# A change to a kernel

A Trainium2 kernel in Tile for eight cores. Each change is traced through the code before it is run; then its result is given, and at the end why.

## The inputs

From the reference program:

~~~python
D_MODEL = 1024
BATCH = 1
SEQ = 256
DEPTH = 2
N_A_LAYERS = DEPTH // 2
N_B_LAYERS = DEPTH - N_A_LAYERS
N_DENSE_LAYERS = (DEPTH + 1) // 2
N_MOE_LAYERS = DEPTH // 2
A_HEADS = 8
A_HEAD_DIM = D_MODEL // A_HEADS
A_WIDTH = A_HEADS * A_HEAD_DIM
A_CHUNK = 32
B_HEADS = 16
B_KV_HEADS = 4
B_GROUP = B_HEADS // B_KV_HEADS
B_HEAD_DIM = D_MODEL // B_HEADS
CMP_BLOCK = 32
CMP_STRIDE = 16
CMP_HIDDEN = 256
SEL_BLOCK = 32
N_SELECT = 8
WINDOW = 512
Q_BLOCK = 64
N_BRANCH = 3
D_FF = 2816
N_EXPERTS = 8
TOP_K = 2
D_FF_EXPERT = 3584
NORM_EPS = 1e-6
SEL_BIG = 1e9
TINY = 1e-30
kernel_name = "yoco_hgrn2_nsa_moe_trunk"
_drawn_inputs = setup_float32
def setup_float32(seed: int = 0) -> dict:
    key = jax.random.key(0)
    ks = jax.random.split(key, 25)
    dh = B_HEAD_DIM
    kv_cols = 6 * B_KV_HEADS * dh
    nsa_cols = B_HEADS * dh + N_BRANCH * B_HEADS
    return {
        "x": _normal(ks[0], (BATCH, SEQ, D_MODEL), 1.0),
        "norm_mix": 1.0 + _normal(ks[1], (DEPTH, D_MODEL), 0.02),
        "norm_ffn": 1.0 + _normal(ks[2], (DEPTH, D_MODEL), 0.02),
        "hgrn_w_in": _normal(ks[3], (N_A_LAYERS, D_MODEL, 4 * A_WIDTH), D_MODEL ** -0.5),
        "hgrn_w_out": _normal(ks[4], (N_A_LAYERS, A_WIDTH, D_MODEL), A_WIDTH ** -0.5),
        "hgrn_g_norm": 1.0 + _normal(ks[5], (N_A_LAYERS, A_HEAD_DIM), 0.02),
        "hgrn_lb_logits": _normal(ks[6], (N_A_LAYERS, A_WIDTH), 0.5),
        "kv_norm": 1.0 + _normal(ks[7], (D_MODEL,), 0.02),
        "kv_w": _normal(ks[8], (D_MODEL, kv_cols), D_MODEL ** -0.5),
        "cmp_pos_k": _normal(ks[9], (CMP_BLOCK, dh), 0.1),
        "cmp_w1_k": _normal(ks[10], (CMP_BLOCK * dh, CMP_HIDDEN), (CMP_BLOCK * dh) ** -0.5),
        "cmp_w2_k": _normal(ks[11], (CMP_HIDDEN, dh), CMP_HIDDEN ** -0.5),
        "cmp_pos_v": _normal(ks[12], (CMP_BLOCK, dh), 0.1),
        "cmp_w1_v": _normal(ks[13], (CMP_BLOCK * dh, CMP_HIDDEN), (CMP_BLOCK * dh) ** -0.5),
        "cmp_w2_v": _normal(ks[14], (CMP_HIDDEN, dh), CMP_HIDDEN ** -0.5),
        "k_norm": 1.0 + _normal(ks[15], (N_BRANCH, dh), 0.02),
        "nsa_w_in": _normal(ks[16], (N_B_LAYERS, D_MODEL, nsa_cols), D_MODEL ** -0.5),
        "nsa_w_out": _normal(ks[17], (N_B_LAYERS, B_HEADS * dh, D_MODEL), (B_HEADS * dh) ** -0.5),
        "nsa_q_norm": 1.0 + _normal(ks[18], (N_B_LAYERS, dh), 0.02),
        "ffn_w_gu": _normal(ks[19], (N_DENSE_LAYERS, D_MODEL, 2 * D_FF), D_MODEL ** -0.5),
        "ffn_w_down": _normal(ks[20], (N_DENSE_LAYERS, D_FF, D_MODEL), D_FF ** -0.5),
        "moe_router": _normal(ks[21], (N_MOE_LAYERS, D_MODEL, N_EXPERTS), D_MODEL ** -0.5),
        "moe_w_gu": _normal(ks[22], (N_MOE_LAYERS, N_EXPERTS, D_MODEL, 2 * D_FF_EXPERT), D_MODEL ** -0.5),
        "moe_w_down": _normal(ks[23], (N_MOE_LAYERS, N_EXPERTS, D_FF_EXPERT, D_MODEL), D_FF_EXPERT ** -0.5),
    }
def setup_float32(seed=0):
    import zlib
    import numpy as np
    out = dict(_drawn_inputs(seed))
    spreads = {}
    factors = {'hgrn_g_norm': 3.165,
     'kv_norm': 5.166,
     'cmp_pos_k': 5.886,
     'k_norm': 4.073,
     'nsa_q_norm': 8.0,
     'cmp_pos_v': 7.895}
    for name, (base, spread) in spreads.items():
        noise = np.random.default_rng([zlib.crc32(name.encode()), seed]).standard_normal(out[name].shape)
        drawn = base * np.exp(spread * noise) if base else spread * noise
        out[name] = __import__('jax').numpy.asarray(drawn.astype(out[name].dtype))
    for name, factor in factors.items():
        out[name] = (out[name] * factor).astype(out[name].dtype)
    return out
def setup_inputs():
    return {k: jnp.asarray(v).astype(jnp.bfloat16) for k, v in setup_float32(0).items()}
~~~

## The kernel

This version passes the check below. Parts that the changes do not touch are left out, as marked.

~~~python
import numpy as np
import concourse.bass as bass
import concourse.tile as tile
from concourse import mybir
F32 = mybir.dt.float32
F16 = mybir.dt.float16
BF = mybir.dt.bfloat16
AF = mybir.ActivationFunctionType
ALU = mybir.AluOpType
AX = mybir.AxisListType
G8 = [list(range(8))]
EPS = 1e-6
LEVELS = [64, 32, 16, 8, 4, 2, 1]
GU = 14336
DN = 8192
SZ = {F32: 4, F16: 2, BF: 2}
def input_shard_spec():
    a = ("core_a", "core_b", "hbm")
    return {
        "hgrn_w_out": (None, None, a),
        "nsa_w_out": (None, None, a),
        "ffn_w_down": (None, a, None),
        "moe_w_down": (None, None, a, None),
    }
def scan_consts():
    u = np.arange(128)[:, None]
    t = np.arange(128)[None, :]
# ... lines 28 to 39 left out
def kernel(tc, ins, outs, dbg=None):
    nc = tc.nc
    I = {k: v for k, v in ins.items()}
# ... lines 43 to 47 left out
    DEPTH = 4
# ... lines 49 to 70 left out
    c_sl = nc.inline_tensor(np.tile(sl, (1, 128, 1)), name="c_sl")
# ... lines 72 to 74 left out
    mm = nc.tensor.matmul
    tr = nc.tensor.transpose
    V, A, P = nc.vector, nc.scalar, nc.gpsimd
    tbl = {"pre": None, "since": []}
    def nosync(a, b):
        tc.add_manual_dep(a.ins, b.ins.name, mybir.DependencyInfo(mybir.DependencyClass.NoSync, mybir.DependencyReason.DATA), reason="table set order")
    def act(o, i, f, **kw):
        r = A.activation(o, i, f, **kw)
        if f in (AF.Exp, AF.Ln, AF.Silu):
            if tbl["pre"] is not None:
                nosync(r, tbl["pre"])
            tbl["since"].append(r)
        return r
    def table(name):
        p = A.preload_act_table_set(name)
        for r in tbl["since"]:
            nosync(p, r)
        tbl["pre"], tbl["since"] = p, []
    with tc.sbuf_pool(name="cst", bufs=1) as K, tc.sbuf_pool(name="big", bufs=1) as BIG, \
            tc.psum_pool(name="ps", bufs=8) as PS:
        class Region:
            def __init__(self, start):
                self.o = start
            def tile(self, shape, dt, name):
                n = int(np.prod(shape[1:])) * SZ[dt]
                t = BIG.tile(shape, dt, name=name, offset=self.o)
                self.o += (n + 31) // 32 * 32
                return t
# ... lines 103 to 107 left out
        def ps(shape, dt=F32):
            return PS.tile(shape, dt, name="ps")
        def dma(o, i):
            nc.sync.dma_start(out=o, in_=i)
        def grp(l):
            for i, (o, a, b) in enumerate(l):
                mm(o, lhsT=a, rhs=b, start=i == 0, stop=i == len(l) - 1, skip_group_check=True)
        LNEXP, SILU = "natural_log_exp_and_others", "silu_and_others"
        table(LNEXP)
        def adma(o, i):
            nc.scalar.dma_start(out=o, in_=i)
        x = R1.tile([128, 2, 1024], BF, name="x")
        xa = I["x"][0]
        i16 = K.tile([128, 256], F16, name="i16")
        ibf = K.tile([128, 512], BF, name="ibf")
        vec0 = K.tile([8, 128], BF, name="vec0")
        vec1 = K.tile([80, 128], BF, name="vec1")
# ... lines 125 to 130 left out
        id16, bl16 = i16[:, 0:128], i16[:, 128:256]
        idb, on128, on1024, blb = (ibf[:, i * 128:(i + 1) * 128] for i in range(4))
        wh = R1.tile([128, 8, 4, 128], BF, name="wh")
# ... lines 134 to 136 left out
        cm = R1.tile([128, 9, 128], F16, name="cm")
        dma(cm[:], c_m[:, :].rearrange("p (l t) -> p l t", l=9))
        msk = R1.tile([128, 8, 128], F16, name="msk")
        dma(msk[:], c_msk[:, :].rearrange("p (l t) -> p l t", l=8))
        dma(vec1[40:41, :], I["hgrn_g_norm"][0:1, :])
        wo = R1.tile([128, 8, 128], BF, name="wo")
        dma(wo[:], I["hgrn_w_out"][0].rearrange("(k p) f -> p k f", p=128))
        xo = K.tile([128, 2, 128], BF, name="xo")
        dma(xo[:], xa.rearrange("(j p) d -> p j d", p=128)[:, :, bass.ds(pid * 128, 128)])
        dma(vec1[0:8, :], I["norm_ffn"][0].rearrange("(k p) -> k p", p=128))
        wg = R3.tile([128, 8, 2, 352], BF, name="wg")
# ... lines 148 to 158 left out
        wgf = R3.tile([128, 8, 2, 352], F16, name="wgf")
        wd = R3.tile([128, 3, 1024], BF, name="wd")
# ... lines 161 to 163 left out
        kvw = W4.tile([128, 8, 6, 64], BF, name="kvw")
        kvf = W4.tile([128, 8, 4, 2, 64], F16, name="kvf")
        vvf = W4.tile([128, 8, 2, 64], F16, name="vvf")
        w2d = W4.tile([128, 2, 2, 64], BF, name="w2d")
# ... lines 168 to 170 left out
        qw = W4.tile([128, 8, 134], BF, name="qw")
        qf = W4.tile([128, 8, 134], F16, name="qf")
# ... lines 173 to 175 left out
        catt = K.tile([128, 414], F16, name="catt")
        dma(catt[:], c_att[:, :])
        csl = K.tile([128, 2], F32, name="csl")
        dma(csl[:], c_sl[bass.ds(pid, 1), :, :].rearrange("o p n -> p (o n)"))
        cvt = K.tile([128, 2], F32, name="cvt")
        dma(cvt[:], c_vt[:, :])
        w1 = W4.tile([128, 2, 16, 256], BF, name="w1")
        w2 = W4.tile([128, 2, 2, 64], BF, name="w2")
# ... lines 184 to 187 left out
        wno = W4.tile([128, 8, 128], BF, name="wno")
        dma(wno[:], I["nsa_w_out"][0].rearrange("(k p) f -> p k f", p=128))
        rw = K.tile([128, 8], BF, name="rw")
        dma(rw[:], I["moe_router"][0][bass.ds(pid * 128, 128), :])
        gow = K.tile([128, 1], BF, name="gow")
        dma(gow[:], I["norm_ffn"][1][bass.ds(pid * 128, 128)].rearrange("(p o) -> p o", o=1))
        cmo = K.tile([128, 1304], F16, name="cmo")
# ... lines 195 to 197 left out
        def bdma(o, i):
            d = nc.sync.dma_start(out=o, in_=i)
            if len(bulk) >= DEPTH:
                tc.add_manual_dep(d.ins, bulk[-DEPTH].ins.name, mybir.DependencyInfo(mybir.DependencyClass.Sync, mybir.DependencyReason.DATA), reason="bounded prefetch queue")
            bulk.append(d)
        mg, md = [], []
        def load_gu(e):
            t = BIG.tile([128, 8, 2, 448], BF, name=f"mg{e}", offset=e * GU)
            mg.append(t)
            src = I["moe_w_gu"][0, e].rearrange("(k p) (s f) -> p k s f", p=128, s=2)
            for s in range(2):
                for k in range(0, 8, 2):
                    bdma(t[:, k:k + 2, s, :], src[:, k:k + 2, s, bass.ds(pid * 448, 448)])
        def load_dn(e):
            t = BIG.tile([128, 4, 1024], BF, name=f"md{e}", offset=(8 * GU + e * DN) if e < 4 else (e - 4) * DN)
            md.append(t)
            P.memset(t[0:64, 3, :], 0.0)
            ds_ = I["moe_w_down"][0, e]
            for k in range(3):
                bdma(t[:, k, :], ds_[k * 128:(k + 1) * 128, :])
            bdma(t[64:128, 3, :], ds_[384:448, :])
        load_gu(0)
        load_gu(1)
        eps = K.tile([128, 1], F32, name="eps")
        V.memset(eps[:], EPS)
        gf = K.tile([128, 6, 8], F32, name="gf")
        hvf = K.tile([128, 8], F32, name="hvf")
        pos = K.tile([128, 2, 16], BF, name="pos")
        p = ps([128, 8], BF)
        tr(p[:], vec0[:], idb[0:8, 0:8])
        V.tensor_copy(gf[:, 0, :], p[:])
        def rstd(o, i, tmp, scale=1.0):
            act(tmp, i, AF.Ln, bias=eps[:i.shape[0], 0:1], scale=scale)
            act(o, tmp, AF.Exp, scale=-0.5)
        S = R1
        ss = S.tile([128, 2, 2], F32, name="ss")
        r0 = S.tile([128, 2], F32, name="r0")
        junk = S.tile([128, 1024], BF, name="junk")
        xn = S.tile([128, 2, 1024], F16, name="xn")
        xnT = S.tile([128, 8, 256], F16, name="xnT")
# ... lines 238 to 250 left out
        grp([(pB[:, j, :], xnT[:, k, j * 128:(j + 1) * 128], wh[:, k, 1:3, :]) for j in range(2) for k in range(8)])
        grp([(pC[:, s, :], wh[:, k, w, :], xnT[:, k, :]) for s, w in ((0, 0), (1, 3)) for k in range(8)])
        p = ps([128, 80], BF)
        tr(p[:], vec1[:], idb[0:80, 0:80])
# ... lines 255 to 257 left out
        nb = S.tile([128, 1024], F32, name="nb")
        L = S.tile([128, 1024], F32, name="L")
        fv = pB[:, :, 0:128]
        def v3(ap):
            return ap.rearrange("p (a b) -> p a b", a=2)
        act(nb[:, 0:256], pA[:, 0:256], AF.Abs)
# ... lines 264 to 269 left out
        lf = S.tile([128, 2, 128], F32, name="lf")
        logf = S.tile([128, 2, 128], F16, name="logf")
        V.scalar_tensor_tensor(lf[:], fv, 0.0, v3(L[:, 256:512]), ALU.min, ALU.subtract)
        V.tensor_scalar(logf[:], lf[:], -200.0, None, ALU.max)
        kt = S.tile([128, 256], F32, name="kt")
        keyT = S.tile([128, 256], F16, name="keyT")
# ... lines 276 to 278 left out
        sg = S.tile([128, 2, 256], F32, name="sg")
        V.scalar_tensor_tensor(sg[:], pC[:], 0.0, v3(L[:, 512:1024]), ALU.min, ALU.subtract)
        act(sg[:], sg[:], AF.Exp)
        qT = S.tile([128, 256], F16, name="qT")
        gs = S.tile([128, 256], F32, name="gs")
        V.tensor_tensor(qT[:], pC[:, 0, :], sg[:, 0, :], ALU.mult)
        V.scalar_tensor_tensor(gs[:], pC[:, 1, :], hvf[:, 0:1], sg[:, 1, :], ALU.mult, ALU.mult)
        vt_ = S.tile([128, 2, 128], F16, name="vt_")
        V.tensor_copy(vt_[:], pB[:, :, 128:256])
        E = S.tile([128, 2, 8, 128], F16, name="E")
        QL = S.tile([128, 2, 8, 128], F16, name="QL")
        KL = S.tile([128, 2, 8, 128], F16, name="KL")
        for j in range(2):
            for half in range(2):
                p = ps([128, 4, 128])
                if half == 0 and j == 1:
                    grp([(p[:, 0, :], logf[:, j, :], cm[:, 8, :]), (p[:, 1:4, :], logf[:, j, :], cm[:, 1:4, :])])
                else:
                    mm(p[:], lhsT=logf[:, j, :], rhs=cm[:, half * 4:half * 4 + 4, :], start=True, stop=True)
                act(E[:, j, half * 4:half * 4 + 4, :], p[:], AF.Exp)
            tt = slice(j * 128, (j + 1) * 128)
            V.tensor_tensor(QL[:, j], E[:, j], qT[:, tt].unsqueeze(1).to_broadcast([128, 8, 128]), ALU.mult)
            V.tensor_tensor(KL[:, j], E[:, j], keyT[:, tt].unsqueeze(1).to_broadcast([128, 8, 128]), ALU.mult)
        sc = S.tile([128, 2, 8, 128], F16, name="sc")
        sx = S.tile([128, 128], F16, name="sx")
        px = ps([128, 128])
        mm(px[:], lhsT=KL[:, 0, 0, :], rhs=QL[:, 1, 0, :], start=True, stop=True)
        A.copy(sx[:], px[:])
        for j in range(2):
            tt = slice(j * 128, (j + 1) * 128)
            for half in range(2):
                p = ps([128, 4, 128])
                for i in range(4):
                    lv = half * 4 + i
                    if lv < 7:
                        mm(p[:, i, :], lhsT=KL[:, j, 1 + lv, :], rhs=QL[:, j, 1 + lv, :], start=True, stop=True)
                    else:
                        mm(p[:, i, :], lhsT=keyT[:, tt], rhs=qT[:, tt], start=True, stop=True)
                V.tensor_tensor(sc[:, j, half * 4:half * 4 + 4, :], p[:], msk[:, half * 4:half * 4 + 4, :], ALU.mult)
        po = ps([128, 256])
        grp([(po[:, j * 128:(j + 1) * 128], vt_[:, j, :], sc[:, j, lv, :]) for j in range(2) for lv in range(8)] + [(po[:, 128:256], vt_[:, 0, :], sx[:])])
        sqo = S.tile([128, 256], BF, name="sqo")
        act(sqo[:], po[:], AF.Square)
        pm = ps([128, 256])
        mm(pm[:], lhsT=on128, rhs=sqo[:], start=True, stop=True)
        rl = K.tile([128, 256], F32, name="rl")
        rr = S.tile([128, 256], F32, name="rr")
        rstd(rr[:], pm[:], rl[:])
        og = S.tile([128, 256], F32, name="og")
        o16 = S.tile([128, 256], F16, name="o16")
        V.tensor_tensor(og[:], po[:], gs[:], ALU.mult)
        V.tensor_tensor(o16[:], og[:], rr[:], ALU.mult)
        def allgather(src, name, shape=None, dt=F16, pool=None):
            dst = (pool or S).tile(shape or [128, 8, 256], dt, name=name)
            with tc.collective(replica_groups=G8, shared_outs=[dst[:]], sems=1) as cc:
                (r,) = cc.sems
                inc = cc.remote_dma_broadcast_einops(dst[:], src, remote_sem=r, repeat="R p f -> S p R f")
                cc.wait_inc(r, inc, acquire=[dst[:]])
            return dst
# ... lines 338 to 347 left out
        xoT = K.tile([128, 256], F32, name="xoT")
        V.tensor_copy(xoT[:], pxo[:].rearrange("p a b -> p (a b)"))
        def outproj(w, src, resid, n):
            p = ps([128, 256])
            for k in range(8):
                mm(p[:], lhsT=w[:, k, :], rhs=src[:, k, :], start=k == 0, stop=k == 7)
            h16 = K.tile([128, 256], F16, name="h16_" + n)
            hf = K.tile([128, 256], F32, name="hf_" + n)
            V.tensor_tensor(h16[:], p[:], resid[:], ALU.add)
            V.tensor_tensor(hf[:], p[:], resid[:], ALU.add)
            return h16, hf
        S = R3
        h1_16, h1 = outproj(wo, oag, xoT, "1")
        h1ag = allgather(h1_16[:], "h1ag")
        def squares(h, n):
            sq = S.tile([128, 8, 256], BF, name="sq" + n)
            act(sq[:, 0:3], h[:, 0:3], AF.Square)
            V.tensor_tensor(sq[:, 3:8], h[:, 3:8], h[:, 3:8], ALU.mult)
            return sq
        def bcast_ms(sq):
            p = ps([128, 256])
            for k in range(8):
                mm(p[:], lhsT=on1024, rhs=sq[:, k, :], start=k == 0, stop=k == 7)
            return p
        def fold(dst, src, g):
            for k in range(8):
                V.tensor_scalar(dst(k), src(k), gf[:, g, k:k + 1], None, ALU.mult)
        sq = squares(h1ag, "1")
        blocks = [(0, 128), (128, 128), (256, 96)]
        pgu = []
        rb = S.tile([128, 256], F32, name="rb")
        aT = S.tile([128, 3, 256], F16, name="aT")
        for b, (o, n) in enumerate(blocks):
            p = ps([128, 2, 256])
            pgu.append(p)
            grp([(p[0:n, s, :], wgf[:, k, s, o:o + n], h1ag[:, k, :]) for k in range(8) for s in range(2)])
            if b == 0:
                pm = bcast_ms(sq)
                rstd(rb[:], pm[:], rl[:])
        table(SILU)
        gu = S.tile([128, 3, 2, 256], F32, name="gu")
        sl_ = S.tile([128, 3, 256], F32, name="sl_")
        for b, (o, n) in enumerate(blocks):
            V.tensor_tensor(gu[0:n, b], pgu[b][0:n], rb[0:n, :].unsqueeze(1).to_broadcast([n, 2, 256]), ALU.mult)
            act(sl_[0:n, b], gu[0:n, b, 0, :], AF.Silu)
            V.tensor_tensor(aT[0:n, b], sl_[0:n, b], gu[0:n, b, 1, :], ALU.mult)
        pd = [ps([128, 2, 256]) for _ in range(4)]
        for b, (o, n) in enumerate(blocks):
            for db in range(8):
                mm(pd[db // 2][:, db % 2, :], lhsT=wd[0:n, b, db * 128:(db + 1) * 128], rhs=aT[0:n, b], start=(b == 0 and db % 2 == 0), stop=(b == 2 and db % 2 == 1), skip_group_check=True)
        part = S.tile([128, 8, 256], F16, name="part")
        for i in range(4):
            if i % 2:
                A.copy(part[:, 2 * i:2 * i + 2], pd[i][:])
            else:
                V.tensor_copy(part[:, 2 * i:2 * i + 2], pd[i][:])
        def a2a_sum(part, n):
            rec = S.tile([128, 8, 256], F16, name="rec" + n)
            with tc.collective(replica_groups=G8, shared_outs=[rec[:]], sems=1) as cc:
                (r,) = cc.sems
                inc = cc.remote_dma_broadcast_einops(rec[:], part[:], remote_sem=r, rearrange="R p S f -> S p R f")
                cc.wait_inc(r, inc, acquire=[rec[:]])
            p = ps([128, 256])
            for k in range(8):
                mm(p[:], lhsT=id16, rhs=rec[:, k, :], start=k == 0, stop=k == 7)
            return p
        table(LNEXP)
# ... lines 415 to 420 left out
        h2_16 = K.tile([128, 256], F16, name="h2_16")
        h2 = K.tile([128, 256], F32, name="h2")
        V.tensor_tensor(h2_16[:], p[:], h1[:], ALU.add)
        V.tensor_tensor(h2[:], p[:], h1[:], ALU.add)
        if dbg == "h1":
            return dbgout(tc, S, out, h1)
        if dbg == "h2":
            return dbgout(tc, S, out, h2)
        load_gu(6)
        load_gu(7)
        S = R4
        h2ag = allgather(h2_16[:], "h2ag")
        pb = ps([128, 4])
        grp([(pb[:, i * 2 + jb:i * 2 + jb + 1], w1[:, i, m_, jb * 128:(jb + 1) * 128], pos[:, i, m_:m_ + 1]) for i in range(2) for jb in range(2) for m_ in range(16)])
        hb = S.tile([128, 4], F32, name="hb")
        V.tensor_copy(hb[:], pb[:])
        nbias = S.tile([128, 2, 414], F32, name="nbias")
        nmask = S.tile([128, 414], F32, name="nmask")
        V.tensor_scalar(nmask[:], catt[:], 0.0, 1e30, ALU.is_lt, ALU.mult)
        for h in range(2):
            V.scalar_tensor_tensor(nbias[:, h, :], catt[:], csl[:, h:h + 1], nmask[:], ALU.mult, ALU.add)
        qg = K.tile([128, 1], F32, name="qg")
        V.tensor_scalar(qg[:], hvf[:, 4:5], 0.125, None, ALU.mult)
# ... lines 444 to 446 left out
        for c2 in range(2):
            grp([(pk[c2][:, c, :], kvf[:, k, c2 * 2 + c].rearrange("p a b -> p (a b)"), h2ag[:, k, :]) for k in range(8) for c in range(2)])
        for k in range(8):
            mm(pq[:], lhsT=qf[:, k, 0:128], rhs=h2ag[:, k, :], start=k == 0, stop=k == 7)
        pm2 = bcast_ms(sq2)
        rb2 = S.tile([128, 256], F32, name="rb2")
        rstd(rb2[:], pm2[:], rl[:])
        epsms = S.tile([128, 256], F32, name="epsms")
        V.tensor_scalar(epsms[:], pm2[:], EPS, EPS * EPS, ALU.mult, ALU.add)
        KT = S.tile([128, 2, 256], F16, name="KT")
        qN = S.tile([128, 256], F16, name="qN")
        tk = S.tile([128, 3, 256], F32, name="tk")
        sqb = S.tile([128, 3, 256], BF, name="sqb")
        act(sqb[:, 0:2], pk[0][:], AF.Square)
        act(sqb[:, 2], pq[:], AF.Square)
        pn = ps([128, 2, 256])
        mm(pn[:], lhsT=blb, rhs=sqb[:, 0:2], start=True, stop=True)
        pn2 = ps([128, 256])
        mm(pn2[:], lhsT=blb, rhs=sqb[:, 2], start=True, stop=True)
        V.tensor_tensor(tk[:, 0:2], pn[:], epsms[:].unsqueeze(1).to_broadcast([128, 2, 256]), ALU.add)
        V.tensor_tensor(tk[:, 2], pn2[:], epsms[:], ALU.add)
        act(tk[:], tk[:], AF.Ln)
        act(tk[:], tk[:], AF.Exp, scale=-0.5)
# ... lines 470 to 472 left out
        a2 = S.tile([128, 2, 128], F16, name="a2")
# ... lines 474 to 477 left out
        pr_ = ps([128, 2])
        grp([(pr_[:, j:j + 1], sq2[:, k, j * 128:(j + 1) * 128], on1024[:, 0:1]) for k in range(8) for j in range(2)])
        rt = S.tile([128, 2], F32, name="rt")
        rt2 = K.tile([128, 2], F32, name="rt2")
        rstd(rt[:], pr_[:], rt2[:])
        Vt = S.tile([128, 2, 128], F16, name="Vt")
        gt = S.tile([128, 2, 6], F32, name="gt")
        pv = ps([128, 2, 128])
        pg = ps([128, 2, 6])
        grp([(pv[:, j, :], h2ag[:, k, j * 128:(j + 1) * 128], vvf[:, k]) for k in range(8) for j in range(2)])
        grp([(pg[:, j, :], h2ag[:, k, j * 128:(j + 1) * 128], qf[:, k, 128:134]) for k in range(8) for j in range(2)])
        for j in range(2):
            V.tensor_scalar(Vt[:, j, :], pv[:, j, :], rt[:, j:j + 1], None, ALU.mult)
            V.tensor_scalar(gt[:, j, :], pg[:, j, :], rt[:, j:j + 1], -80.0, ALU.mult, ALU.max)
        act(gt[:], gt[:], AF.Exp, scale=-1.0)
        V.tensor_scalar(gt[:], gt[:], 1.0, None, ALU.add)
        V.reciprocal(gt[:], gt[:])
        ph = ps([128, 4, 15])
        grp([(ph[:, i * 2 + jb, :], w1[:, i, m_, jb * 128:(jb + 1) * 128], a2[:, i, m_:m_ + 113:8]) for i in range(2) for jb in range(2) for m_ in range(16)])
        hx = S.tile([128, 4, 15], F32, name="hx")
        he = S.tile([128, 4, 15], F32, name="he")
        hid = S.tile([128, 4, 15], F16, name="hid")
        V.tensor_tensor(hx[:], ph[:], hb[:].unsqueeze(2).to_broadcast([128, 4, 15]), ALU.add)
        V.tensor_scalar(he[:], hx[:], -80.0, None, ALU.max)
        act(he[:], he[:], AF.Exp, scale=-1.0)
        V.tensor_scalar(he[:], he[:], 1.0, None, ALU.add)
        V.reciprocal(he[:], he[:])
        V.tensor_tensor(hid[:], hx[:], he[:], ALU.mult)
        pc = ps([128, 64])
        pc1 = ps([15, 64])
        for jb in range(2):
            mm(pc[:, 0:15], lhsT=w2d[:, jb].rearrange("p a b -> p (a b)"), rhs=hid[:, jb, :], start=jb == 0, stop=jb == 1)
        for jb in range(2):
            mm(pc1[:], lhsT=hid[:, 2 + jb, :], rhs=w2[:, 1, jb, :], start=jb == 0, stop=jb == 1)
        Vc = S.tile([15, 64], F16, name="Vc")
        A.copy(Vc[:], pc1[:])
        kcs = S.tile([128, 15], BF, name="kcs")
        act(kcs[:], pc[:, 0:15], AF.Square)
        pcn = ps([128, 15])
        mm(pcn[:], lhsT=blb, rhs=kcs[:], start=True, stop=True)
        kcr = S.tile([128, 2, 15], F32, name="kcr")
        rstd(kcr[:, 1], pcn[:], kcr[:, 0])
        kcT = S.tile([128, 15], F16, name="kcT")
        V.scalar_tensor_tensor(kcT[:], pc[:, 0:15], hvf[:, 1:2], kcr[:, 1], ALU.mult, ALU.mult)
        Pr = S.tile([128, 4, 2, 256], F16, name="Pr")
        ns = S.tile([128, 4, 2, 256], F32, name="ns")
        nm = S.tile([128, 4, 3], F32, name="nm")
        sm = S.tile([128, 4, 3], F32, name="sm")
        wgt = S.tile([128, 4, 3], F32, name="wgt")
        for h in range(2):
            hp = slice(h * 64, (h + 1) * 64)
            for t in range(2):
# ... lines 530 to 533 left out
                for c in range(2):
                    mm(p[:, c, 0:nk], lhsT=qN[hp, t * 128:(t + 1) * 128], rhs=KT[hp, c, 0:nk], start=True, stop=True)
                for c in range(2):
                    V.tensor_tensor(ns[:, u, c, 0:nk], nbias[:, h, bo:bo + nk], p[:, c, 0:nk], ALU.subtract)
# ... lines 538 to 540 left out
        for h in range(2):
            hp = slice(h * 64, (h + 1) * 64)
            for t in range(2):
                mm(pcs[h][:, t, :], lhsT=qN[hp, t * 128:(t + 1) * 128], rhs=kcT[hp, :], start=True, stop=True)
        nsc = S.tile([128, 4, 15], F32, name="nsc")
        Pc = S.tile([128, 4, 15], F16, name="Pc")
# ... lines 547 to 550 left out
        act(Pc[:], nsc[:], AF.Exp, scale=-1.0)
        V.tensor_reduce(sm[:, :, 0:1].rearrange("p a o -> p (a o)"), Pc[:], AX.X, ALU.add)
        V.reciprocal(sm[:], sm[:])
        for h in range(2):
            V.tensor_tensor(wgt[:, 2 * h:2 * h + 2], sm[:, 2 * h:2 * h + 2], gt[:, :, 3 * h:3 * h + 3], ALU.mult)
            V.tensor_tensor(wgt[:, 2 * h:2 * h + 2, 0], wgt[:, 2 * h:2 * h + 2, 0], cvt[:], ALU.mult)
        dg = S.tile([128, 4, 3, 128], F16, name="dg")
        for u in range(4):
            for c in range(3):
                V.tensor_scalar(dg[:, u, c], id16, wgt[:, u, c:c + 1], None, ALU.mult)
        o2 = S.tile([128, 256], F16, name="o2")
        PT = S.tile([128, 4, 5, 128], F16, name="PT")
        for h in range(2):
            for t in range(2):
                u = h * 2 + t
                blks = [(c, kb) for c in range(2) for kb in range(t + 1)]
                p = ps([128, 4, 128])
                for i, (c, kb) in enumerate(blks):
                    mm(p[:, i, :], lhsT=Pr[:, u, c, kb * 128:(kb + 1) * 128], rhs=dg[:, u, 1 + c], start=True, stop=True)
                n = len(blks)
                if u % 2:
                    A.copy(PT[:, u, 0:n], p[:, 0:n])
                else:
                    V.tensor_copy(PT[:, u, 0:n], p[:, 0:n])
                p2 = ps([15, 128])
                mm(p2[:], lhsT=Pc[:, u, :], rhs=dg[:, u, 0], start=True, stop=True)
                V.tensor_copy(PT[0:15, u, 4], p2[:])
                hp = slice(h * 64, (h + 1) * 64)
                pau = ps([128, 128])
                po_ = pau[hp, :]
                for i, (c, kb) in enumerate(blks):
                    mm(po_, lhsT=Vt[:, kb, c * 64:(c + 1) * 64], rhs=PT[:, u, i], start=i == 0, stop=False)
                mm(po_, lhsT=Vc[:], rhs=PT[0:15, u, 4], start=False, stop=True)
                V.tensor_copy(o2[hp, t * 128:(t + 1) * 128], po_)
        if dbg == "o2":
            return dbgout(tc, S, out, o2)
        o2ag = allgather(o2[:], "o2ag", pool=K)
        for e in range(4):
            load_dn(e)
        S = R6
        hgo = K.tile([128, 256], F32, name="hgo")
        gof = K.tile([128, 1], F32, name="gof")
        V.tensor_copy(gof[:], gow[:])
        V.tensor_scalar(hgo[:], h2[:], gof[:, 0:1], None, ALU.mult)
        ph3 = ps([128, 256])
        for k in range(8):
            mm(ph3[:], lhsT=wno[:, k, :], rhs=o2ag[:, k, :], start=k == 0, stop=k == 7)
        hg16 = K.tile([128, 256], F16, name="hg16")
        h3_16 = K.tile([128, 256], F16, name="h3_16")
        sq3 = K.tile([128, 256], BF, name="sq3")
        V.scalar_tensor_tensor(hg16[:], ph3[:], gof[:, 0:1], hgo[:], ALU.mult, ALU.add)
        V.tensor_tensor(h3_16[:], ph3[:], h2[:], ALU.add)
        V.tensor_tensor(sq3[:], h3_16[:], h3_16[:], ALU.mult)
        if dbg == "h3":
            return dbgout(tc, S, out, h3_16)
        pt = ps([128, 2, 128], F16)
        for j in range(2):
            tr(pt[:, j, :], hg16[:, j * 128:(j + 1) * 128], id16)
        prt = ps([128, 2, 9])
        grp([(prt[:, j, 0:8], hg16[:, j * 128:(j + 1) * 128], rw[:]) for j in range(2)] + [(prt[:, j, 8:9], sq3[:, j * 128:(j + 1) * 128], on1024[:, 0:1]) for j in range(2)])
        pay = K.tile([128, 146], F32, name="pay")
        A.copy(pay[:, 0:128].bitcast(F16), pt[:].rearrange("p a b -> p (a b)"))
        V.tensor_copy(pay[:, 128:146], prt[:].rearrange("p a b -> p (a b)"))
        ag3f = allgather(pay[:], "ag3f", [128, 8, 146], F32)
        ag3 = ag3f[:].bitcast(F16)
        pt2 = ps([128, 2, 128], F16)
        for j in range(2):
            tr(pt2[:, j, :], h3_16[:, j * 128:(j + 1) * 128], id16)
        h3t = K.tile([128, 2, 128], F16, name="h3t")
        V.tensor_copy(h3t[:], pt2[:])
        lg = K.tile([128, 2, 9], F32, name="lg")
        V.tensor_reduce(lg[:].rearrange("p a b -> p (a b)"), ag3f[:, :, 128:146].rearrange("p r c -> p c r"), AX.X, ALU.add)
        top = K.tile([128, 2, 8], F32, name="top")
        idx = K.tile([128, 2, 8], mybir.dt.uint32, name="idx")
        oh = K.tile([128, 2, 2, 8], F16, name="oh")
        pre = K.tile([128, 2, 2, 8], F16, name="pre")
        sel = K.tile([128, 2, 8], F16, name="sel")
        prs = K.tile([128, 2, 8], F16, name="prs")
# ... lines 629 to 632 left out
        idxf = K.tile([128, 2, 2], F32, name="idxf")
        V.tensor_copy(idxf[:], idx[:, :, 0:2])
        idxb = idxf[:].unsqueeze(3).to_broadcast([128, 2, 2, 8])
        V.tensor_tensor(oh[:], io8b, idxb, ALU.is_equal)
        V.tensor_tensor(sel[:], oh[:, :, 0, :], oh[:, :, 1, :], ALU.add)
        V.tensor_tensor(pre[:], io8b, idxb, ALU.is_gt)
        V.tensor_tensor(prs[:], pre[:, :, 0, :], pre[:, :, 1, :], ALU.add)
        r3 = K.tile([128, 2], F32, name="r3")
        r3t = K.tile([128, 2], F32, name="r3t")
        rstd(r3[:], lg[:, :, 8], r3t[:])
        prk = ps([128, 2, 8])
        grp([(prk[:, 0, :], tri16, sel[:, 0]), (prk[:, 1, :], tri16, sel[:, 1]), (prk[:, 1, :], one16, sel[:, 0])])
        pcn = ps([128, 2, 8])
        grp([(pcn[:, i, :], one16, [sel, prs][i][:, j]) for i in range(2) for j in range(2)])
        posn = K.tile([128, 2, 8], F32, name="posn")
        V.scalar_tensor_tensor(posn[:], sel[:], 1000.0, prk[:], ALU.mult, ALU.add)
        cnt = K.tile([128, 2, 8], F32, name="cnt")
        cnti = K.tile([128, 2, 8], mybir.dt.int32, name="cnti")
        V.tensor_scalar(cnt[:, 0], pcn[:, 0], 1.0, None, ALU.max)
        V.tensor_copy(cnt[:, 1], pcn[:, 1])
        V.tensor_copy(cnti[:], cnt[:])
        Gm = S.tile([128, 2, 8, 256], BF, name="Gm")
        for e in range(8):
            for j in range(2):
                V.tensor_scalar(Gm[:, j, e], io256, posn[:, j, e:e + 1], r3[:, j:j + 1], ALU.is_equal, ALU.mult)
        dl = K.tile([128, 2], F32, name="dl")
        wk = K.tile([128, 2, 2], F32, name="wk")
        V.tensor_tensor(dl[:], top[:, :, 1], top[:, :, 0], ALU.subtract)
        V.tensor_tensor(dl[:], dl[:], r3[:], ALU.mult)
        act(dl[:], dl[:], AF.Exp)
        V.tensor_scalar(wk[:, :, 0], dl[:], 1.0, None, ALU.add)
        V.reciprocal(wk[:, :, 0], wk[:, :, 0])
        V.tensor_tensor(wk[:, :, 1], wk[:, :, 0], dl[:], ALU.mult)
        table(SILU)
        n_reg = {}
        shp = {}
        for en, eng in (("t", nc.tensor), ("v", V), ("s", A)):
            n_reg[en] = [eng.value_load(cnti[0:1, 0, e:e + 1], min_val=1, max_val=256) for e in range(8)]
            shp[en] = [eng.shape_register(e) for e in range(8)]
            if en == "t":
                for e in range(8):
                    eng.move_shape([shp[en][e]], [[(1, n_reg[en][e])]])
            else:
                for e in range(8):
                    eng.move_shape([shp[en][e]], [[(1, n_reg[en][e]), (256, 2)]])
        b_reg = {en: [eng.value_load(cnti[0:1, 1, e:e + 1], min_val=0, max_val=512) for e in range(8)] for en, eng in (("v", V), ("s", A))}
        pga = [ps([128, 2, 256]) for _ in range(2)]
        pgu = [ps([128, 2, 256]) for _ in range(4)]
        pdn = [ps([128, 2, 256]) for _ in range(2)]
        for i, t in enumerate(pga + pgu + pdn):
            if i % 2:
                V.memset(t[:], 0.0)
            else:
                A.memzero(t[:]) if hasattr(A, "memzero") else V.memset(t[:], 0.0)
        Xe = [S.tile([128, 8, 256], BF, name=f"Xe{i}") for i in range(2)]
        Ae = S.tile([128, 8, 4, 256], BF, name="Ae")
        sg2 = S.tile([128, 2, 2, 256], F16, name="sg2")
        P.memset(sg2[:], 0.0)
        def gather(e):
            st = shp["t"][e]
            for q in range(4):
                p = pga[q % 2]
                for kk in range(2):
                    k = q * 2 + kk
                    for j in range(2):
                        mm(p[:, kk, :].shape_from_register(st), lhsT=ag3[:, k, j * 128:(j + 1) * 128], rhs=Gm[:, j, e, :].shape_from_register(st),
                           start=(kk == 0 and j == 0), stop=(kk == 1 and j == 1), skip_group_check=True)
                o = Xe[e % 2][:, 2 * q:2 * q + 2, :]
                if q % 2:
                    A.activation(o.shape_from_register(shp["s"][e]), p[:].shape_from_register(shp["s"][e]), AF.Copy)
                else:
                    V.tensor_copy(o.shape_from_register(shp["v"][e]), p[:].shape_from_register(shp["v"][e]))
        def gateup(e):
            st, X = shp["t"][e], Xe[e % 2]
            w = mg[e]
            plan = [[w[:, :, 0, 0:128], w[:, :, 0, 128:256]], [w[:, :, 0, 256:384], w[:, :, 0, 320:448]],
                    [w[:, :, 1, 0:128], w[:, :, 1, 128:256]], [w[:, :, 1, 256:384], w[:, :, 1, 320:448]]]
            for b, ws in enumerate(plan):
                for i, wv in enumerate(ws):
                    for k in range(8):
                        mm(pgu[b][:, i, :].shape_from_register(st), lhsT=wv[:, k], rhs=X[:, k, :].shape_from_register(st),
                           start=(i == 0 and k == 0), stop=(i == len(ws) - 1 and k == 7), skip_group_check=True)
            ss_ = shp["s"][e]
            for b in range(2):
                act(sg2[:, b].shape_from_register(ss_), pgu[b][:].shape_from_register(ss_), AF.Silu)
            V.tensor_tensor(Ae[:, e, 0:2], sg2[:, 0], pgu[2][:], ALU.mult)
            V.tensor_tensor(Ae[:, e, 2:4], sg2[:, 1], pgu[3][:], ALU.mult)
        gather(0)
        for e in range(8):
# ... lines 722 to 726 left out
        psl = K.tile([128, 2, 2, 8], F32, name="psl")
        prb = K.tile([128, 2, 8], F32, name="prb")
        sl2 = K.tile([128, 2, 2], F32, name="sl2")
        RY = Region(3 * GU)
        Cj = RY.tile([128, 2, 2, 512], F16, name="Cj")
        Cs = RY.tile([128, 4, 256], F16, name="Cs")
        Y = RY.tile([128, 8, 768], F16, name="Y")
        Rr = RY.tile([128, 8, 512], F16, name="Rr")
        Yr = RY.tile([128, 4, 128], F16, name="Yr")
        yo = RY.tile([128, 2, 128], BF, name="yo")
        yag = RY.tile([128, 8, 256], BF, name="yag")
        V.tensor_tensor(prb[:], posn[:], cnt[:, 1].unsqueeze(1).to_broadcast([128, 2, 8]), ALU.add)
        V.tensor_tensor(psl[:], oh[:], prb[:].unsqueeze(2).to_broadcast([128, 2, 2, 8]), ALU.mult)
        V.tensor_reduce(sl2[:], psl[:], AX.X, ALU.add)
        V.tensor_scalar(sl2[:], sl2[:], -1000.0, None, ALU.add)
        for j in range(2):
            for i in range(2):
                V.tensor_scalar(Cj[:, j, i], io512, sl2[:, j, i:i + 1], wk[:, j, i:i + 1], ALU.is_equal, ALU.mult)
            V.tensor_tensor(Cj[:, j, 0], Cj[:, j, 0], Cj[:, j, 1], ALU.add)
        for h in range(2):
            grp([(pga[h][:, sb % 2, j * 128:(j + 1) * 128], Cj[:, j, 0, sb * 128:(sb + 1) * 128], id16) for sb in (2 * h, 2 * h + 1) for j in range(2)])
            V.tensor_copy(Cs[:, 2 * h:2 * h + 2], pga[h][:])
        for e in range(8):
            st = shp["t"][e]
            wv = md[e]
            for ib in range(4):
                p = pdn[ib % 2]
                for ii in range(2):
                    i = ib * 2 + ii
                    for k in range(4):
                        mm(p[:, ii, :].shape_from_register(st), lhsT=wv[:, k, i * 128:(i + 1) * 128], rhs=Ae[:, e, k, :].shape_from_register(st),
                           start=(ii == 0 and k == 0), stop=(ii == 1 and k == 3), skip_group_check=True)
                if ib % 2 == 0:
                    V.tensor_copy(Y[:, ib * 2:ib * 2 + 2, bass.ds(b_reg["v"][e], 256)], p[:])
                else:
                    A.copy(Y[:, ib * 2:ib * 2 + 2, bass.ds(b_reg["s"][e], 256)], p[:])
        with tc.collective(replica_groups=G8, shared_outs=[Rr[:]], sems=1) as cc:
            (r,) = cc.sems
            inc = cc.remote_dma_broadcast_einops(Rr[:], Y[:, :, 0:512], remote_sem=r, rearrange="R p S f -> S p R f")
            cc.wait_inc(r, inc, acquire=[Rr[:]])
        py = ps([128, 4, 128])
        grp([(py[:, sb, :], Rr[:, i, sb * 128:(sb + 1) * 128], id16) for sb in range(4) for i in range(8)])
        V.tensor_copy(Yr[:], py[:])
        pf = ps([128, 2, 128])
        grp([(pf[:, j, :], Cs[:, sb, j * 128:(j + 1) * 128], Yr[:, sb, :]) for j in range(2) for sb in range(4)])
        V.tensor_tensor(yo[:], pf[:], h3t[:], ALU.add)
        S = RY
        with tc.collective(replica_groups=G8, shared_outs=[yag[:]], sems=1) as cc:
            (r,) = cc.sems
            inc = cc.remote_dma_broadcast_einops(yag[:], yo[:].rearrange("p a b -> p (a b)"), remote_sem=r, repeat="R p f -> S p R f")
            cc.wait_inc(r, inc, acquire=[yag[:]])
        for j in range(2):
            dma(out[0][j * 128:(j + 1) * 128, :].rearrange("p (r f) -> p r f", r=8), yag[:, :, j * 128:(j + 1) * 128])
def dbgout(tc, S, out, t):
    o = S.tile([128, 256], BF, name="dbgo")
    tc.nc.vector.tensor_copy(o[:], t[:])
    tc.nc.sync.dma_start(out=out[0][0:128, 0:256], in_=o[:])
~~~

## The check

Each version is built for the chip and then run in the instruction-level simulator with its race detector on. The run must end, and the outputs must be finite and agree with the reference within bounds. A version can fail by a data race, a semaphore race, a deadlock, NaN or inf, wrong values, a read of memory that it has not written, or a refusal by the build. The simulator fills memory that was never written with NaN and refuses most reads of bytes that still belong to an earlier tile. Tile gives a tile its slot at its first write; tiles of one tag take their slots in the order in which the code first writes them, while other ready work may be reordered; a deadlock over slots is found when the kernel is built.

## Change 1, to the kernel above

~~~diff
--- before.py
+++ after.py
@@ -664,26 +664,13 @@
         V.reciprocal(wk[:, :, 0], wk[:, :, 0])
         V.tensor_tensor(wk[:, :, 1], wk[:, :, 0], dl[:], ALU.mult)
         table(SILU)
-        n_reg = {}
-        shp = {}
-        for en, eng in (("t", nc.tensor), ("v", V), ("s", A)):
-            n_reg[en] = [eng.value_load(cnti[0:1, 0, e:e + 1], min_val=1, max_val=256) for e in range(8)]
-            shp[en] = [eng.shape_register(e) for e in range(8)]
-            if en == "t":
-                for e in range(8):
-                    eng.move_shape([shp[en][e]], [[(1, n_reg[en][e])]])
-            else:
-                for e in range(8):
-                    eng.move_shape([shp[en][e]], [[(1, n_reg[en][e]), (256, 2)]])
-        b_reg = {en: [eng.value_load(cnti[0:1, 1, e:e + 1], min_val=0, max_val=512) for e in range(8)] for en, eng in (("v", V), ("s", A))}
-        pga = [ps([128, 2, 256]) for _ in range(2)]
-        pgu = [ps([128, 2, 256]) for _ in range(4)]
-        pdn = [ps([128, 2, 256]) for _ in range(2)]
-        for i, t in enumerate(pga + pgu + pdn):
-            if i % 2:
-                V.memset(t[:], 0.0)
-            else:
-                A.memzero(t[:]) if hasattr(A, "memzero") else V.memset(t[:], 0.0)
+        ET = mybir.EngineType
+        engs = (("t", nc.tensor), ("v", V), ("s", A))
+        n_val = nc.values_load_multi_w_load_instructions(cnti[0:1, 0, :], engines=[g.engine for _, g in engs], skip_runtime_bounds_check_because="counts are at least 1 and at most the 256 tokens")[1]
+        shp = {en: [eng.shape_register(e) for e in range(8)] for en, eng in engs}
+        for e in range(8):
+            nc.tensor.move_shape([shp["t"][e]], [[(1, n_val[e])]])
+            A.move_shape([shp["s"][e]], [[(1, n_val[e]), (256, 2)]])
         Xe = [S.tile([128, 8, 256], BF, name=f"Xe{i}") for i in range(2)]
         Ae = S.tile([128, 8, 4, 256], BF, name="Ae")
         sg2 = S.tile([128, 2, 2, 256], F16, name="sg2")
@@ -691,20 +678,18 @@
         def gather(e):
             st = shp["t"][e]
             for q in range(4):
-                p = pga[q % 2]
+                p = ps([128, 2, 256])
                 for kk in range(2):
                     k = q * 2 + kk
                     for j in range(2):
                         mm(p[:, kk, :].shape_from_register(st), lhsT=ag3[:, k, j * 128:(j + 1) * 128], rhs=Gm[:, j, e, :].shape_from_register(st),
                            start=(kk == 0 and j == 0), stop=(kk == 1 and j == 1), skip_group_check=True)
                 o = Xe[e % 2][:, 2 * q:2 * q + 2, :]
-                if q % 2:
-                    A.activation(o.shape_from_register(shp["s"][e]), p[:].shape_from_register(shp["s"][e]), AF.Copy)
-                else:
-                    V.tensor_copy(o.shape_from_register(shp["v"][e]), p[:].shape_from_register(shp["v"][e]))
+                A.activation(o.shape_from_register(shp["s"][e]), p[:].shape_from_register(shp["s"][e]), AF.Copy)
         def gateup(e):
             st, X = shp["t"][e], Xe[e % 2]
             w = mg[e]
+            pgu = [ps([128, 2, 256]) for _ in range(4)]
             plan = [[w[:, :, 0, 0:128], w[:, :, 0, 128:256]], [w[:, :, 0, 256:384], w[:, :, 0, 320:448]],
                     [w[:, :, 1, 0:128], w[:, :, 1, 128:256]], [w[:, :, 1, 256:384], w[:, :, 1, 320:448]]]
             for b, ws in enumerate(plan):
@@ -744,22 +729,24 @@
                 V.tensor_scalar(Cj[:, j, i], io512, sl2[:, j, i:i + 1], wk[:, j, i:i + 1], ALU.is_equal, ALU.mult)
             V.tensor_tensor(Cj[:, j, 0], Cj[:, j, 0], Cj[:, j, 1], ALU.add)
         for h in range(2):
-            grp([(pga[h][:, sb % 2, j * 128:(j + 1) * 128], Cj[:, j, 0, sb * 128:(sb + 1) * 128], id16) for sb in (2 * h, 2 * h + 1) for j in range(2)])
-            V.tensor_copy(Cs[:, 2 * h:2 * h + 2], pga[h][:])
+            pch = ps([128, 2, 256])
+            grp([(pch[:, sb % 2, j * 128:(j + 1) * 128], Cj[:, j, 0, sb * 128:(sb + 1) * 128], id16) for sb in (2 * h, 2 * h + 1) for j in range(2)])
+            V.tensor_copy(Cs[:, 2 * h:2 * h + 2], pch[:])
+        b_val = nc.values_load_multi_w_load_instructions(cnti[0:1, 1, :], engines=[V.engine, A.engine], min_val=0, max_val=512)[1]
         for e in range(8):
             st = shp["t"][e]
             wv = md[e]
             for ib in range(4):
-                p = pdn[ib % 2]
+                p = ps([128, 2, 256])
                 for ii in range(2):
                     i = ib * 2 + ii
                     for k in range(4):
                         mm(p[:, ii, :].shape_from_register(st), lhsT=wv[:, k, i * 128:(i + 1) * 128], rhs=Ae[:, e, k, :].shape_from_register(st),
                            start=(ii == 0 and k == 0), stop=(ii == 1 and k == 3), skip_group_check=True)
                 if ib % 2 == 0:
-                    V.tensor_copy(Y[:, ib * 2:ib * 2 + 2, bass.ds(b_reg["v"][e], 256)], p[:])
+                    V.tensor_copy(Y[:, ib * 2:ib * 2 + 2, bass.ds(b_val[e], 256)], p[:])
                 else:
-                    A.copy(Y[:, ib * 2:ib * 2 + 2, bass.ds(b_reg["s"][e], 256)], p[:])
+                    A.copy(Y[:, ib * 2:ib * 2 + 2, bass.ds(b_val[e], 256)], p[:])
         with tc.collective(replica_groups=G8, shared_outs=[Rr[:]], sems=1) as cc:
             (r,) = cc.sems
             inc = cc.remote_dma_broadcast_einops(Rr[:], Y[:, :, 0:512], remote_sem=r, rearrange="R p S f -> S p R f")
~~~

### Trace

1. Inventory, in diff order.
 - Hunk 1a: `value_load` per engine becomes one `values_load_multi_w_load_instructions(cnti[0:1, 0, :], ...)` over TensorE, VectorE and ScalarE. Shape registers are still allocated for t, v and s, but `move_shape` is issued only on t and s. `ET` is unused.
 - Hunk 1b: the eight long-lived PSUM tiles `pga`, `pgu`, `pdn` and the loop that zeroes them are removed.
 - Hunk 2a: `gather` takes a new `ps([128, 2, 256])` per q, and every copy goes to ScalarE.
 - Hunk 2b: `gateup` takes four new `ps` tiles per expert.
 - Hunk 3: `Cs` goes through a new `pch`; the offsets load as `b_val`, later, with bounds 0 to 512; the down loop takes a new `ps` per `ib`.

2. New names and registers. `cnti` is written by `V.tensor_copy(cnti[:], cnt[:])` before the first load, and row 1 is still intact at the moved `b_val` load, because no printed line rewrites it. `cnti[0:1, 0, :]` holds eight values, indexed by e from 0 to 7. `n_val` is used on TensorE and ScalarE, both in the engine list; `b_val` is used on VectorE and ScalarE, both listed. Offsets reach at most 512, and 512+256 = 768 is the width of `Y`, so the stated bounds fit. How the builder bounds `n_val` without `min_val` and `max_val` is not printed; `cnt[:, 0]` is raised to at least 1 and cannot exceed 256 tokens, so the values themselves are legal.

3. Does anything still read `shp["v"]`, which now is never filled? The only old use was the `V.tensor_copy` in `gather` for even q, and that line is gone. The printed code has no other. Lines 722 to 726, the body of the expert loop, are left out and cannot be checked.

4. Slots. `ps` has `bufs=8`, each tile one 2 KiB bank: 2*256*4 = 2048 bytes. In expert 0, `gather` uses four tiles one after another, each freed by its ScalarE copy. `gateup` then holds four at once, freed by the two Silu calls and the two VectorE products. All four are written by TensorE before the readers, and the readers wait for no later tile. A middle expert needs four for `gateup` plus those of a gather in flight, within eight. The down loop has one tile per `ib`, 32 in all, each freed by a copy. No cycle of slots appears; `py` and `pf` come after.

5. ScalarE reading PSUM in `gather`: `A.activation(o.shape_from_register(...), p[:].shape_from_register(...), AF.Copy)`. The matmuls write columns 0 to n-1 of both halves kk=0 and 1, and the register shape `[[(1, n), (256, 2)]]` reads n columns of each 256-wide half. Both sides agree, so only written columns are read. `Xe` is written over n columns and read in `gateup` through `st`, also n. Expert 7 behaves in the same way. The start flag is at kk=0, j=0 only; it clears the written-bits of the whole bank, so kk=1 overwrites first and then adds. The sums are sound.

6. Now `gateup` with real numbers. There are 256 tokens times two choices = 512 assignments over eight experts, so n averages 64. Take n=64 for expert 0. For b=2 the matmuls write `pgu[2][:, i, :].shape_from_register(st)`, that is columns 0 to 63 of each half. Columns 64 to 255 of both halves are untouched by this tile. `start=(i == 0 and k == 0)` clears bits, not data, as the Trainium skill's PSUM page states, so it supplies no contents either. The Silu reads `pgu[b][:].shape_from_register(ss_)`, 64 columns, and is covered.

7. The products are not shaped: `V.tensor_tensor(Ae[:, e, 0:2], sg2[:, 0], pgu[2][:], ALU.mult)`. This reads all 512 columns of the bank. `P.memset(sg2[:], 0.0)` covers the `sg2` side; the question is who wrote columns 64 to 255 of `pgu[2]`. Formerly the loop over `pga + pgu + pdn` wrote zeros there through `V.memset` or `A.memzero`, once, for a tile that lived through all experts. That loop is removed and no line in `gateup` replaces it. Those bytes hold whatever an earlier tile of the slot left (a gather tile or earlier), or were never written. A multiplication by zero in `sg2` does not avoid the read. The simulator refuses most reads of bytes that belong to an earlier tile, and fills unwritten ones with NaN.

8. Would every expert need n=256 for this to be harmless? Yes: only n=256 covers the bank, and eight experts at 256 would total 2048 assignments against 512. So at least some expert reads uncovered columns on any schedule.

9. The down loop has the same hole: `V.tensor_copy(Y[..., bass.ds(b_val[e], 256)], p[:])` and `A.copy(...)` read 256 columns of both halves while the matmuls write n of each. Formerly `pdn` had been zeroed.

10. Would the stale numbers reach the output if the read were allowed? `Ae` is consumed only through `st`, n columns. In `Y`, expert e's tail starts at b+n and is overwritten by expert e+1 at its offset; the last tail lies at 512 or above, while the collective sends `Y[:, :, 0:512]`. Wrong finite values are therefore not the expected symptom; the illegal read itself is.

11. `pch`: for each h the group writes four 128-column pieces, sb%2 in 0 and 1 and j in 0 and 1, filling 512 columns before `V.tensor_copy(Cs..., pch[:])`. This one is fully covered.

12. Weighing. The builder's view of the new load call remains unknown. The certain fault on the printed lines is the unshaped VectorE read of `pgu[2][:]` in the first expert with n below 256, ahead of the down-loop copies. The forecast is a refused read of PSUM bytes that the new tile has not written and that still hold an earlier tile's data.

Verdict before the run: it reads memory that it has not written, or goes out of bounds (chance of passing: 12 in 100).

### Result

The version read memory that it had not written, or went out of bounds.

~~~text
concourse.bass_interp.WorkerFailure: Worker process crashed during simulation: 1 (exit code 1), 2 (exit code 1), 3 (exit code 1), 4 (exit code 1), 5 (exit code 1), 6 (exit code 1), 7 (exit code 1), 8 (exit code 1)
Worker 1 raised RuntimeError: Attempt to read data for psum tensor ps_1390 (id: 78) accessed memory that's potentially conflicting with
- ps_1059 (line 109, id: 53)
- ps_1136 (line 109, id: 62)
~~~

## Trying a fix

Step 7 found it: ps_1390, made at line 109 by ps, fits a pgu[2] whose unshaped product read crosses bytes of ps_1059 and ps_1136. Step 9's down-loop reads share the gap. One repair is to write the unwritten columns of each new tile that is read at full width, before its matmuls.

~~~diff
--- before.py
+++ after.py
@@ -694,4 +694,6 @@
                     [w[:, :, 1, 0:128], w[:, :, 1, 128:256]], [w[:, :, 1, 256:384], w[:, :, 1, 320:448]]]
             for b, ws in enumerate(plan):
+                if b >= 2:
+                    V.memset(pgu[b][:], 0.0)
                 for i, wv in enumerate(ws):
                     for k in range(8):
@@ -739,4 +741,5 @@
             for ib in range(4):
                 p = ps([128, 2, 256])
+                V.memset(p[:], 0.0)
                 for ii in range(2):
                     i = ib * 2 + ii
~~~

Each full-width read now finds the whole bank written by its own tile, and the start flag still makes the first matmul overwrite the zeros. Gather tiles and the Silu inputs are read only over n columns. The memsets keep the order of first writes and need no ninth slot. What remains open is the later b_val load with its runtime bounds check, and the left-out expert loop. Chance of passing: 80 in 100.

The patched version passed the check.

The run confirms that zeroing these tiles cures the fault; the gather and Silu tiles needed none. It does not show which read was refused, tests neither memset alone, and the version was not run on a chip. The matmuls on those tiles now wait for a VectorE memset each; the rest of the change stays.

## Why change 1 failed

The deciding rule is the stated check: most reads of bytes that still belong to an earlier tile are refused, whether or not the values are used. Before the change `pga + pgu + pdn` lived through all experts and were zeroed once by `V.memset` or `A.memzero`, so the same unshaped reads met only their own bytes.

On a chip (not run) the printed code suggests no harm: `Ae` is read only through `st`, and each tail in `Y` is overwritten or lies at 512 or above, while `Y[:, :, 0:512]` is sent.

The trace in hindsight. The forecast was right, and step 7 decided it.

The recount holds: 2 + 4 + 2 = 8 removed tiles, 512 / 8 = 64 tokens on average, 32 down-loop tiles, and a 512 + 256 = 768 limit for `Y`.

Step 9's second instance follows from the same lines; the patched version covers it with `V.memset(p[:], 0.0)`, though no run tests it apart from the products in `gateup`. The doubt about the new load calls in steps 2 and 12 is settled by the passing run, as is that of step 3 about the left-out expert loop, so far as the check exercises them. Step 12's choice of the first refused read stays likely, since the message names no reading line.

To carry over. When a change replaces long-lived zeroed PSUM tiles by fresh ones per use, compare the columns each register-shaped matmul writes with those each reader takes. Under this check, for most reads, every column that a reader takes must have been written in its own tile first, even if the extra columns never reach the output.
